# A change to a kernel

A Trainium2 kernel in Tile for eight cores. Each change is traced through the code before it is run; then its result is given, and at the end why.

## The inputs

From the reference program:

~~~python
D_MODEL = 1024
BATCH = 1
SEQ = 2048
DEPTH = 1
D_MIX = D_MODEL
ATT_HEADS = 8
HEAD_DIM = 64
D_ATT = ATT_HEADS * HEAD_DIM
D_CONV = D_MIX - D_ATT
DILATED_PATTERNS = ((128, 1), (512, 4), (2048, 16))
ROPE_THETA = 500000.0
ROT_DIM = HEAD_DIM // 4
CONV_WIDTH = 31
N_MEM = 256
XATT_HEADS = 4
XATT_HEAD_DIM = D_MODEL // XATT_HEADS
D_FF = 4 * D_MODEL
D_IN = 3 * D_ATT + 2 * D_CONV
EPS = 1e-6
NEG_INF = -1e30
kernel_name = "hybrid_dilated_swa_conformer_encoder"
_drawn_inputs = setup_float32
def setup_float32(seed: int = 0) -> dict:
    key = jax.random.key(0)
    ks = jax.random.split(key, 20)
    f32 = jnp.float32
    def w(k, shape, fan_in):
        return jax.random.normal(k, shape, f32) * (fan_in ** -0.5)
    def gain(k, shape):
        return 1.0 + 0.02 * jax.random.normal(k, shape, f32)
    return {
        "x": jax.random.normal(ks[0], (BATCH, SEQ, D_MODEL), f32),
        "mem": jax.random.normal(ks[1], (BATCH, N_MEM, D_MODEL), f32),
        "norm_mix_g": gain(ks[2], (DEPTH, D_MODEL)),
        "w_in": w(ks[3], (DEPTH, D_MODEL, D_IN), D_MODEL),
        "conv_w": w(ks[4], (DEPTH, CONV_WIDTH, D_CONV), CONV_WIDTH),
        "conv_b": 0.02 * jax.random.normal(ks[5], (DEPTH, D_CONV), f32),
        "conv_ln_g": gain(ks[6], (DEPTH, D_CONV)),
        "conv_ln_b": 0.02 * jax.random.normal(ks[7], (DEPTH, D_CONV), f32),
        "w_out": w(ks[8], (DEPTH, D_MIX, D_MODEL), D_MIX),
        "norm_x_g": gain(ks[9], (DEPTH, D_MODEL)),
        "norm_mem_g": gain(ks[10], (DEPTH, D_MODEL)),
        "w_xq": w(ks[11], (DEPTH, D_MODEL, D_MODEL), D_MODEL),
        "w_xk": w(ks[12], (DEPTH, D_MODEL, D_MODEL), D_MODEL),
        "w_xv": w(ks[13], (DEPTH, D_MODEL, D_MODEL), D_MODEL),
        "w_xo": w(ks[14], (DEPTH, D_MODEL, D_MODEL), D_MODEL),
        "norm_mlp_g": gain(ks[15], (DEPTH, D_MODEL)),
        "w_up": w(ks[16], (DEPTH, D_MODEL, D_FF), D_MODEL),
        "w_down": w(ks[17], (DEPTH, D_FF, D_MODEL), D_FF),
        "norm_final_g": gain(ks[18], (D_MODEL,)),
    }
def setup_float32(seed=0):
    import zlib
    import numpy as np
    out = dict(_drawn_inputs(seed))
    spreads = {}
    factors = {'norm_mix_g': 5.658,
     'conv_b': 3.518,
     'conv_ln_g': 5.356,
     'conv_ln_b': 6.51,
     'norm_x_g': 8.0,
     'norm_mem_g': 8.0,
     'norm_mlp_g': 9.89,
     'norm_final_g': 8.463}
    for name, (base, spread) in spreads.items():
        noise = np.random.default_rng([zlib.crc32(name.encode()), seed]).standard_normal(out[name].shape)
        drawn = base * np.exp(spread * noise) if base else spread * noise
        out[name] = __import__('jax').numpy.asarray(drawn.astype(out[name].dtype))
    for name, factor in factors.items():
        out[name] = (out[name] * factor).astype(out[name].dtype)
    return out
def setup_inputs():
    return {k: jnp.asarray(v).astype(jnp.bfloat16) for k, v in setup_float32(0).items()}
~~~

## The kernel

This version passes the check below. Parts that the changes do not touch are left out, as marked.

~~~python
import math
import ml_dtypes
import numpy as np
import concourse.bass as bass
from concourse import mybir
from concourse.libnrt import PhysicalAddress
from concourse.replica_groups import get_dma_mask_from_physical, logical_to_physical_core_id
from concourse.kernels.custom_comms.mesh import tile_mesh_allgather_device, tile_mesh_alltoall_device
BF = mybir.dt.bfloat16
F32 = mybir.dt.float32
HF = mybir.dt.float16
AF = mybir.ActivationFunctionType
ALU = mybir.AluOpType
AX = mybir.AxisListType
G = [list(range(8))]
EPS = 1e-6
NEG = -1e30
ALL = ("core_a", "core_b", "hbm")
def input_shard_spec():
    return {
        "conv_w": (None, None, ALL),
        "conv_b": (None, ALL),
        "mem": (None, "hbm", None),
        "w_xq": (None, None, ("core_a", "core_b")),
        "w_xk": (None, None, ("core_a", "core_b")),
        "w_xv": (None, None, ("core_a", "core_b")),
        "w_xo": (None, ("core_a", "core_b"), None),
    }
def off_of(p):
    return 64 * (p // 64) + 2 * (p % 32) + (p % 64) // 32
def make_consts():
# ... lines 32 to 36 left out
    def band(rel):
        return np.where((rel >= 0) & (rel <= 128), 0.0, NEG)
    m1 = band(koff[None, :] - off[:, None])
    m2 = band(w[None, :] - p[:, None])
    m3 = np.where(np.abs(p[None, :] - p[:, None]) <= 64, 0.0, NEG)
    first, last = w[None, :] < 64, w[None, :] >= 192
    masks["m1"] = m1
    masks["m1F"] = np.where(first, NEG, m1)
    masks["m1L"] = np.where(last, NEG, m1)
    masks["m2"] = m2
    masks["m2F"] = np.where(first, NEG, m2)
    masks["m2L"] = np.where(last, NEG, m2)
    masks["m3"] = m3
    def dup(m, h, other=None):
        r = m[64 * h:64 * h + 64]
        return np.concatenate([r, r if other is None else other[64 * h:64 * h + 64]], 0)
    for h in range(2):
        masks[f"h1{h}"] = dup(m1, h)
        masks[f"h2{h}"] = dup(m2, h)
        masks[f"h3{h}"] = dup(m3, h)
    masks["h1F"] = dup(masks["m1F"], 0, m1)
    masks["h1L"] = dup(m1, 1, masks["m1L"])
    masks["h2F"] = dup(masks["m2F"], 0)
    masks["h2L"] = dup(masks["m2L"], 1)
    cols["ident"] = np.eye(128)
    cols["ident2"] = (p[:, None] % 64 == np.arange(64)[None, :]) * 1.0
    R = np.zeros((128, 128))
# ... lines 64 to 78 left out
    for gi, grp in enumerate((cols, masks)):
        at = 0
        for k, v in grp.items():
            pos[k] = (gi, at, v.shape[1])
            at += v.shape[1]
        arrs.append(np.concatenate(list(grp.values()), axis=1).astype(ml_dtypes.bfloat16))
    half = 8
    freqs = (500000.0 ** (-np.arange(0, 16, 2, dtype=np.float32) / 16)).astype(np.float32)
# ... lines 87 to 93 left out
def kernel(tc, ins, outs):
    nc = tc.nc
    PE, ACT, DVE, POOL, SP = nc.tensor, nc.scalar, nc.vector, nc.gpsimd, nc.sync
# ... lines 97 to 101 left out
    def bcast(ap, axis, n):
        a = ap.unsqueeze(axis)
        shp = list(a.shape)
        shp[axis] = n
        return a.to_broadcast(shp)
    with (
        tc.sbuf_pool(name="pers", bufs=1) as P,
        tc.sbuf_pool(name="wts", bufs=4) as WT,
        tc.psum_pool(name="ps", bufs=4) as PS,
        tc.manual_schedule(engines={mybir.EngineType.PE, mybir.EngineType.Activation, mybir.EngineType.Pool}),
    ):
        def ps_s(name="s", dt=F32, cols=512):
            return PS.tile([128, cols], dt, name=name, tag="s", bufs=4)
        def ps_o(name="o", dt=F32, cols=512):
            return PS.tile([128, cols], dt, name=name, tag="o", bufs=4)
        early_cm = tc.sbuf_pool(name="early", bufs=1)
        E = early_cm.__enter__()
        x_cm = tc.sbuf_pool(name="xpool", bufs=1)
        X = x_cm.__enter__()
        wz = P.tile([128, 512], BF, name="wz")
        DVE.memset(wz[:], 0.0)
        ones2 = P.tile([128, 128], BF, name="ones2")
# ... lines 124 to 126 left out
        win = X.tile([128, 5, 8, 64], BF, name="win")
        wsrc = ins["w_in"][0]
        order = [1, 0, 2, 4, 3]
        def load_win(j):
            ACT.dma_start(
                out=win[:, j],
                in_=wsrc[:, bass.ds(pid_a * 64 + 512 * j, 64)].rearrange("(k p) n -> p k n", p=128),
            )
        load_win(order[0])
        ACT.preload_act_table_set("natural_log_exp_and_others")
        def warm(n, cols=512):
            wp = ps_o("warm")
            for _ in range(n):
                PE.matmul(wp[:, 0:cols], lhsT=wz[:, 0:128], rhs=wz[:, 0:cols], start=True, stop=True)
        warm(20)
        gcol = P.tile([128, 5, 8], BF, name="gcol")
        def wtile(name):
            return WT.tile([128, 8, 1024], BF, name=name, tag="w", bufs=4)
# ... lines 145 to 147 left out
        def load_x(nb, e):
            SP.dma_start_transpose(out=xb[e][nb], in_=xv[e][nb * 256:(nb + 1) * 256, :])
# ... lines 150 to 154 left out
        C = [P.tile([128, c.shape[1]], BF, name=f"consts{i}") for i, c in enumerate(carr)]
# ... lines 156 to 158 left out
        def cc(key):
            g, a, n = cpos[key]
            return C[g][:, a:a + n]
        ident = cc("ident")
        ident2 = cc("ident2")
        identh = P.tile([128, 128], HF, name="identh")
        tabs = X.tile([128, 2, 1024], F32, name="tabs")
        POOL.memset(tabs[:, 0, :], 1.0)
        POOL.memset(tabs[:, 1, :], 0.0)
        vs = E.tile([128, 1280], HF, name="vs")
        kr = E.tile([128, 1280], HF, name="kr")
        U = E.tile([128, 1040], HF, name="U")
# ... lines 171 to 173 left out
        T34 = E.tile([128, 34], BF, name="T34")
# ... lines 175 to 178 left out
        cwr = E.tile([31, 128], BF, name="cwr")
        cb = E.tile([128, 1], BF, name="cb")
        lng = E.tile([128, 2, 8], BF, name="lng")
# ... lines 182 to 186 left out
        cbf = E.tile([128, 1], F32, name="cbf")
        POOL.tensor_copy(cbf[:], cb[:])
        SP.dma_start(out=C[1][:], in_=cdram[1][:, :])
        memT = E.tile([128, 8, 128], BF, name="memT")
        SP.dma_start_transpose(out=memT[:], in_=ins["mem"][0])
        wqT = E.tile([128, 2, 1024], BF, name="wqT")
        SP.dma_start_transpose(out=wqT[:], in_=ins["w_xq"][0])
        wkv = E.tile([128, 2, 8, 256], BF, name="wkv")
        for i, nm in enumerate(("w_xk", "w_xv")):
            SP.dma_start(out=wkv[:, i], in_=ins[nm][0].rearrange("(k p) n -> p k n", p=128))
        wxo = E.tile([128, 2, 1024], BF, name="wxo")
        SP.dma_start(out=wxo[:], in_=ins["w_xo"][0].rearrange("(k p) n -> p k n", p=128))
        gfin = P.tile([128, 1024], BF, name="gfin")
        gfq = P.tile([128, 256], BF, name="gfq")
        quad = P.tile([128, 128], F32, name="quad")
# ... lines 202 to 208 left out
        def load_wo(i):
            for e in range(2):
                SP.dma_start(
                    out=wo[i][64 * e:64 * e + 64],
                    in_=ins["w_out"][0][512 * i:512 * i + 512, :].rearrange("(r d) n -> d r n", d=64),
                )
        load_wo(1)
        def load_w(name, src, gate=None):
            t = wtile(name)
            v = src.rearrange("(k p) n -> p k n", p=128)
            for hh in range(2):
                if gate is not None and gate[hh] is not None:
                    hold(t[:, 4 * hh, 0:1], gate[hh])
                SP.dma_start(out=t[:, 4 * hh:4 * hh + 4, :], in_=v[:, 4 * hh:4 * hh + 4, :])
            return t
        def hold(dst, after):
            ACT.copy(dst, after[:, 0:1])
        epsc = P.tile([128, 4], F32, name="epsc")
# ... lines 227 to 230 left out
        def power(dst, ss, col):
            POOL.tensor_scalar(dst, ss, 1.0 / 1024, EPS, ALU.mult, ALU.add)
            POOL.tensor_tensor(dst, dst, epsc[:, col:col + 1].to_broadcast([128, dst.shape[1]]), op=ALU.pow)
        def scale_win(j):
            DVE.tensor_tensor(win[:, j].bitcast(HF), win[:, j], bcast(gcol[:, 0, :], 2, 64), op=ALU.mult)
        scale_win(order[0])
        rbc = X.tile([128, 1024], F32, name="rbc")
        sqp_cm = tc.sbuf_pool(name="sq", bufs=2)
        SQ = sqp_cm.__enter__()
        qs = X.tile([128, 1024], HF, name="qs")
        ks = X.tile([128, 1024], HF, name="ks")
        av = X.tile([128, 1024], HF, name="av")
        tg = X.tile([128, 1024], HF, name="tg")
        qr = E.tile([128, 1024], HF, name="qr")
        s2t = {}
        def squares(nb, es=(0, 1)):
            for e in es:
                sq = SQ.tile([128, 8, 256], HF, name="sq")
                ACT.activation(sq[:], xb[e][nb], AF.Square, scale=1.0 / 16)
                s4 = SQ.tile([128, 4, 256], HF, name="s4")
                DVE.tensor_tensor(s4[:], sq[:, 0:4, :], sq[:, 4:8, :], op=ALU.add)
                s2t[e, nb] = SQ.tile([128, 2, 256], HF, name="s2", tag="s2", bufs=4)
                DVE.tensor_tensor(s2t[e, nb][:], s4[:, 0:2, :], s4[:, 2:4, :], op=ALU.add)
        def proj(pt, j, nb):
            cs = slice(256 * (nb % 2), 256 * (nb % 2) + 256)
            for k in range(8):
                for e in range(2):
                    PE.matmul(
                        pt[64 * e:64 * e + 64, cs], lhsT=win[:, j, k, :].bitcast(HF), rhs=xb[e][nb][:, k, :],
                        start=(k == 0), stop=(k == 7), skip_group_check=True,
                    )
        def rms(hf):
# ... lines 263 to 272 left out
            lt = SQ.tile([128, 512], F32, name="lt", bufs=1)
            ACT.activation(lt[:], ssp[:], AF.Ln, scale=0.25, bias=epsc[:, 0:1])
            ACT.activation(rbc[:, hs], lt[:], AF.Exp, scale=-0.5)
        def evac_qk(hf, pj):
            hs = slice(512 * hf, 512 * hf + 512)
            DVE.tensor_tensor(ks[:, hs], pj[1][:], rbc[:, hs], op=ALU.mult)
            DVE.scalar_tensor_tensor(qs[:, hs], pj[0][:], 0.125, rbc[:, hs], ALU.mult, ALU.mult)
        def rope(hf, which=(0, 1)):
            hs = slice(512 * hf, 512 * hf + 512)
            for src, dst, o in [((ks, kr, 128), (qs, qr, 0))[w_] for w_ in which]:
                rp = ps_s("rp")
                PE.matmul(rp[:], lhsT=cc("rot"), rhs=src[:, hs], start=True, stop=True)
                t1 = SQ.tile([128, 512], F32, name="t1")
                POOL.tensor_tensor(t1[:], src[:, hs], tabs[:, 0, hs], op=ALU.mult)
                t2 = SQ.tile([128, 512], F32, name="t2", bufs=1)
                DVE.tensor_tensor(t2[:], rp[:], tabs[:, 1, hs], op=ALU.mult)
                DVE.tensor_tensor(dst[:, o + 512 * hf:o + 512 * hf + 512], t1[:], t2[:], op=ALU.add)
        def evac_g(hf, pj):
            hs = slice(512 * hf, 512 * hf + 512)
            DVE.scalar_tensor_tensor(tg[:, hs], pj[4][:], -1.0, rbc[:, hs], ALU.mult, ALU.mult)
            DVE.tensor_scalar(tg[:, hs], tg[:, hs], 80.0, None, ALU.min)
        def gate_g(hf):
            hs = slice(512 * hf, 512 * hf + 512)
            gl = SQ.tile([128, 512], F32, name="gl", bufs=1)
            ACT.activation(gl[:], tg[:, hs], AF.Exp)
            ACT.activation(gl[:], gl[:], AF.Ln, bias=epsc[:, 3:4])
            ACT.activation(tg[:, hs], gl[:], AF.Exp, scale=-1.0)
            DVE.tensor_tensor(U[:, 8 + 512 * hf:520 + 512 * hf], tg[:, hs], av[:, hs], op=ALU.mult)
        def evac_va(hf, pj):
            hs = slice(512 * hf, 512 * hf + 512)
            DVE.tensor_tensor(vs[:, 128 + 512 * hf:640 + 512 * hf], pj[2][:], rbc[:, hs], op=ALU.mult)
            DVE.tensor_tensor(av[:, hs], pj[3][:], rbc[:, hs], op=ALU.mult)
# ... lines 305 to 342 left out
        D = E.tile([128, 34, 64], BF, name="D")
# ... lines 344 to 356 left out
        rope(1, (1,))
        proj(pj1[3], 3, 3)
        D_cps = ps_o("cp")
        for s in range(5):
            PE.matmul(D_cps[:], lhsT=D[:, 2 * s:2 * s + 2, :].rearrange("p a b -> p (a b)"), rhs=U[:, s:s + 512], start=(s == 0), stop=False)
        evac_g(1, pj1)
        evac_va(1, pj1)
        gate_g(1)
        sqp_cm.__exit__(None, None, None)
        x_cm.__exit__(None, None, None)
        y_cm = tc.sbuf_pool(name="ypool", bufs=1, reuse_waits="tile")
        Y = y_cm.__enter__()
        qn = E.tile([128, 16, 2, 32], HF, name="qn")
        kn = E.tile([128, 18, 2, 32], HF, name="kn")
        vn = E.tile([128, 18, 2, 32], HF, name="vn")
        for t in (kn, vn):
            POOL.memset(t[0:64, 0], 0.0)
            POOL.memset(t[64:128, 17], 0.0)
        def blocks(dst, src):
            for e in range(2):
                for h in range(2):
                    rows, er = slice(64 * h, 64 * h + 64), slice(64 * e, 64 * e + 64)
                    o = 1 if h == 0 else 0
                    b0 = 0 if h == 0 else 15
                    POOL.tensor_copy(dst[rows, o:o + 17, e, :], src[er, 128 + 32 * b0:128 + 32 * b0 + 544].rearrange("p (b i) -> p b i", i=32))
        blocks(kn, kr)
        for e in range(2):
            for h in range(2):
                POOL.tensor_copy(qn[64 * h:64 * h + 64, :, e, :], qr[64 * e:64 * e + 64, 512 * h:512 * h + 512].rearrange("p (b i) -> p b i", i=32))
        blocks(vn, vs)
        qnf = qn[:].rearrange("p b e i -> p (b e i)")
        knf = kn[:].rearrange("p b e i -> p (b e i)")
        vnf = vn[:].rearrange("p b e i -> p (b e i)")
        junk_cm = tc.sbuf_pool(name="junk", bufs=2)
        J = junk_cm.__enter__()
        cy = Y.tile([128, 1024], HF, name="cy")
        V1 = E.tile([128, 17, 64], HF, name="V1")
        V2 = E.tile([128, 2, 5, 128], HF, name="V2")
        V3 = E.tile([128, 8, 128], HF, name="V3")
        msq = Y.tile([128, 8, 128], HF, name="msq")
        memg = Y.tile([128, 8, 128], F32, name="memg")
        memn = Y.tile([128, 8, 128], HF, name="memn")
        mrl = E.tile([128, 128], F32, name="mrl")
        kvT = Y.tile([128, 4, 128], HF, name="kvT")
        gmo = Y.tile([128, 1024], HF, name="gmo")
        mmo = Y.tile([128, 1024], HF, name="mmo")
        gm = WT.tile([128, 8, 8, 128], HF, name="gm", tag="w", bufs=4)
        mm_ = WT.tile([128, 8, 1024], HF, name="mm", tag="w", bufs=4)
        cr = P.tile([128, 8, 128], HF, name="cr")
        def fill_v3():
            vt = ps_o("vt", HF, 1024)
            for r8 in range(8):
                PE.transpose(vt[:, 128 * r8:128 * r8 + 128], vs[:, 128 + r8:128 + r8 + 8 * 127 + 1:8], identh)
            ACT.copy(V3[:].rearrange("p a b -> p (a b)"), vt[:])
        def fill_v2(r2):
            vt = ps_o("vt", HF, 1024)
            for j in range(5):
                st = 128 + 2 * (128 * j - 64) + r2
                PE.transpose(vt[:, 128 * j:128 * j + 128], vs[:, st:st + 255:2], identh)
            ACT.copy(V2[:, r2].rearrange("p a b -> p (a b)"), vt[:, 0:640])
        def fill_v1(h):
            vt = ps_o("vt", HF, 1024)
            js = list(range(0, 9)) if h == 0 else list(range(9, 17))
            for i, j in enumerate(js):
                kc = (2 * j - 16 * h) * 64
                PE.transpose(vt[:, 64 * i:64 * i + 64], vnf[64 * h:64 * h + 64, kc:kc + 128], identh[64 * h:64 * h + 64, 64 * h:64 * h + 64])
            ACT.copy(V1[:, js[0]:js[0] + len(js), :].rearrange("p a b -> p (a b)"), vt[:, 0:64 * len(js)])
        cps = {0: D_cps}
        def fill_conv(hf, s0, s1):
            if hf not in cps:
                cps[hf] = ps_o("cp")
            for s in range(s0, s1):
                o0 = 8 + 512 * hf + (s - 8)
                PE.matmul(cps[hf][:], lhsT=D[:, 2 * s:2 * s + 2, :].rearrange("p a b -> p (a b)"), rhs=U[:, o0:o0 + 512], start=(s == 0), stop=(s == 16))
            if s1 == 17:
                ACT.activation(cy[:, 512 * hf:512 * hf + 512], cps[hf][:], AF.Identity, bias=cbf[:])
        def prep_mem():
            ACT.activation(msq[:], memT[:], AF.Square, scale=1.0 / 16)
            POOL.tensor_tensor(memg[:], memT[:], bcast(gcol[:, 3, :], 2, 128), op=ALU.mult)
        def fill_ms():
            mp = ps_o("mp")
            for k in range(8):
                PE.matmul(mp[:, 0:128], lhsT=ones2[:], rhs=msq[:, k, :], start=(k == 0), stop=(k == 7))
            ACT.activation(mrl[:], mp[:, 0:128], AF.Ln, scale=0.25, bias=epsc[:, 0:1])
            ACT.activation(mrl[:], mrl[:], AF.Exp, scale=-0.5)
            POOL.tensor_tensor(memn[:], memg[:], bcast(mrl[:], 1, 8), op=ALU.mult)
        def fill_kv(i):
            if i == 0:
                cps["kv"] = ps_o("kp")
            kp = cps["kv"]
            for d in range(2):
                o = 256 * i + 128 * d
                for k in range(8):
                    PE.matmul(kp[:, o:o + 128], lhsT=wkv[:, i, k, 128 * d:128 * d + 128], rhs=memn[:, k, :], start=(k == 0), stop=(k == 7), skip_group_check=True)
            if i == 1:
                ACT.activation(kvT[:, 0:2].rearrange("p a b -> p (a b)"), kp[:, 0:256], AF.Copy, scale=1.0 / 16)
                ACT.copy(kvT[:, 2:4].rearrange("p a b -> p (a b)"), kp[:, 256:512])
        def fill_g(hf):
            gp = ps_o("gp")
            for k in range(4):
                for d in range(2):
                    kk = 4 * hf + k
                    PE.matmul(gp[:, 128 * k:128 * k + 128], lhsT=wqT[:, d, 128 * kk:128 * kk + 128], rhs=kvT[:, d, :], start=(d == 0), stop=(d == 1), skip_group_check=True)
            ACT.copy(gmo[:, 512 * hf:512 * hf + 512], gp[:])
        def fill_m(hf):
            mp = ps_o("mp2")
            for d in range(2):
                PE.matmul(mp[:], lhsT=kvT[:, 2 + d, :], rhs=wxo[:, d, 512 * hf:512 * hf + 512], start=(d == 0), stop=(d == 1))
            ACT.copy(mmo[:, 512 * hf:512 * hf + 512], mp[:])
        m1 = E.tile([128, 16], F32, name="m1")
        m2 = E.tile([128, 16], F32, name="m2")
        m3 = E.tile([128, 16], F32, name="m3")
        def rowmax(ps_ap, mask, mcol):
            n = mask.shape[1]
            jt = J.tile([128, 256], BF, name="jt")
            DVE.tensor_tensor_reduce(
                out=jt[:, 0:n], in0=ps_ap, in1=mask, scale=1.0, scalar=-3.0e38,
                op0=ALU.add, op1=ALU.max, accum_out=mcol,
            )
        def p3_cols(t, o, e, r8):
            return t[64 * e:64 * e + 64, o + r8:o + r8 + 8 * 127 + 1:8]
        def p2_cols(t, o, e, r2, a0, n):
            st = o + 2 * a0 + r2
            return t[64 * e:64 * e + 64, st:st + 2 * (n - 1) + 1:2]
        def max3(g3):
            sp = [ps_s("a3"), ps_s("a3")]
            for i in range(4):
                r8 = 4 * g3 + i
                for e in range(2):
                    PE.matmul(sp[e][:, 128 * i:128 * i + 128], lhsT=p3_cols(qr, 0, e, r8), rhs=p3_cols(kr, 128, e, r8), start=True, stop=True, skip_group_check=True)
            for e in range(2):
                for i in range(4):
                    r8 = 4 * g3 + i
                    rowmax(sp[e][:, 128 * i:128 * i + 128], cc("m3"), m3[:, 2 * r8 + e:2 * r8 + e + 1])
        def max2(r2, cp):
            sp = [ps_s("a2"), ps_s("a2")]
            for i in range(2):
                c = 2 * cp + i
                for e in range(2):
                    PE.matmul(sp[e][:, 256 * i:256 * i + 256], lhsT=p2_cols(qr, 0, e, r2, 128 * c, 128), rhs=p2_cols(kr, 128, e, r2, 128 * c - 64, 256), start=True, stop=True, skip_group_check=True)
            for e in range(2):
                for i in range(2):
                    c = 2 * cp + i
                    col = (2 * r2 + e) * 4 + c
                    mk = cc("m2F") if c == 0 else cc("m2L") if c == 3 else cc("m2")
                    rowmax(sp[e][:, 256 * i:256 * i + 256], mk, m2[:, col:col + 1])
        def max1(ip):
            sp = [ps_s("a1"), ps_s("a1")]
            for i in range(2):
                for h in range(2):
                    Tl = 2 * ip + i
                    kc = (2 * Tl) * 64
                    PE.matmul(sp[h][:, 256 * i:256 * i + 256], lhsT=qnf[64 * h:64 * h + 64, 128 * Tl:128 * Tl + 128], rhs=knf[64 * h:64 * h + 64, kc:kc + 256], start=True, stop=True, skip_group_check=True)
            for h in range(2):
                for i in range(2):
                    T = 8 * h + 2 * ip + i
                    mk = cc("m1F") if T == 0 else cc("m1L") if T == 15 else cc("m1")
                    rowmax(sp[h][:, 256 * i:256 * i + 256], mk, m1[:, T:T + 1])
        max3(0)
        max3(1)
        fill_conv(0, 5, 9)
        m3b = E.tile([128, 16], BF, name="m3b")
        DVE.tensor_copy(m3b[:], m3[:])
        A3 = Y.tile([128, 128], BF, name="A3")
        for b in range(2):
            POOL.tensor_tensor(
                A3[:, 64 * b:64 * b + 64].rearrange("p (e x i) -> p e x i", e=2, x=4),
                bcast(m3b[:].rearrange("p (i e) -> p e i", e=2), 2, 4),
                cc("s3")[:, 64 * b:64 * b + 64].rearrange("p (e x i) -> p e x i", e=2, x=4),
                op=ALU.mult,
            )
        prep_mem()
        xown = P.tile([128, 2, 1024], BF, name="xown")
        ACT.dma_start(out=xown[:], in_=x[bass.ds(pid_a * 256, 256), :].rearrange("(p e) d -> p e d", e=2))
        max2(0, 0)
        fill_ms()
        fill_conv(0, 9, 13)
        max2(0, 1)
        fill_conv(0, 13, 17)
        max2(1, 0)
        fill_conv(1, 0, 5)
        max2(1, 1)
        fill_conv(1, 5, 10)
        m2b = E.tile([128, 16], BF, name="m2b")
        DVE.tensor_copy(m2b[:], m2[:])
        A2 = Y.tile([128, 4, 128], BF, name="A2")
        for c in range(4):
            for b in range(2):
                POOL.tensor_tensor(
                    A2[:, c, 64 * b:64 * b + 64].rearrange("p (e x i) -> p e x i", e=2, x=16),
                    bcast(m2b[:].rearrange("p (i e c) -> p c e i", e=2, c=4)[:, c], 2, 16),
                    cc("s2")[:, 64 * b:64 * b + 64].rearrange("p (e x i) -> p e x i", e=2, x=16),
                    op=ALU.mult,
                )
        max1(0)
        fill_conv(1, 10, 14)
        max1(1)
        fill_conv(1, 14, 17)
        fill_kv(0)
        hold(wo[0][:, 0, 0:1], cy)
        load_wo(0)
        with nc.allow_non_contiguous_dma(reason="small gain vectors"):
            SP.dma_start(out=gcol[:, 2, :], in_=ins["norm_mlp_g"][0].rearrange("(k p) -> p k", p=128))
        for q in range(4):
            SP.dma_start(out=gfq[32 * q:32 * q + 32, :], in_=ins["norm_final_g"][256 * q:256 * q + 256].unsqueeze(0).to_broadcast([32, 256]))
        SP.dma_start(out=gfin[:], in_=ins["norm_final_g"][:].unsqueeze(0).to_broadcast([128, 1024]))
        tile_mesh_alltoall_device(tc, cr[:], cy[:].rearrange("p (s n) -> p s n", s=8), replica_groups=G)
        max1(2)
        fill_kv(1)
        fill_v3()
        max1(3)
        pm = ps_s("pm")
        PE.matmul(pm[:, 0:16], lhsT=A3[:], rhs=cc("b3"), start=True, stop=True, skip_group_check=True)
        for c in range(4):
            PE.matmul(pm[:, 16 + 4 * c:20 + 4 * c], lhsT=A2[:, c, :], rhs=cc("b2"), start=True, stop=True, skip_group_check=True)
        fill_v2(0)
        fill_v2(1)
        fill_v1(0)
        fill_v1(1)
        fill_g(0)
        fill_g(1)
        uc = Y.tile([128, 8, 128], HF, name="uc")
        usq = Y.tile([128, 8, 128], HF, name="usq")
        crs = E.tile([128, 128], F32, name="crs")
        z0 = Y.tile([128, 8, 128], HF, name="z0")
        zz = Y.tile([128, 8, 128], HF, name="zz")
        zc = Y.tile([128, 8, 128], HF, name="zc")
        zl = Y.tile([128, 8, 128], F32, name="zl")
        sg = Y.tile([128, 8, 128], HF, name="sg")
        cs_ = Y.tile([128, 8, 128], HF, name="cs")
        lnf = E.tile([128, 2, 8], F32, name="lnf")
        mu = E.tile([128, 128], HF, name="mu")
        crh = E.tile([128, 128], HF, name="crh")
        POOL.tensor_copy(lnf[:], lng[:])
        def ln_mean():
            mean = ps_s("mean")
            for r in range(8):
                PE.matmul(mean[:, 0:128], lhsT=cc("lnm"), rhs=cr[:, r, :], start=(r == 0), stop=(r == 7))
            ACT.copy(mu[:], mean[:, 0:128])
            POOL.tensor_tensor(uc[:], cr[:], bcast(mu[:], 1, 8), op=ALU.subtract)
        def ln_sq():
            DVE.scalar_tensor_tensor(usq[:], uc[:], 1.0 / 256, uc[:], ALU.mult, ALU.mult)
        def ln_var():
            var = ps_s("var")
            for r in range(8):
                PE.matmul(var[:, 0:128], lhsT=cc("lnm"), rhs=usq[:, r, :], start=(r == 0), stop=(r == 7))
            ACT.activation(crs[:], var[:, 0:128], AF.Ln, scale=256.0, bias=epsc[:, 0:1])
            ACT.activation(crh[:], crs[:], AF.Exp, scale=-0.5)
            for hh, eng in enumerate((DVE, POOL)):
                hs = slice(4 * hh, 4 * hh + 4)
                eng.tensor_tensor(z0[:, hs], uc[:, hs], bcast(crh[:], 1, 4), op=ALU.mult)
                for r in range(4 * hh, 4 * hh + 4):
                    eng.tensor_scalar(zz[:, r, :], z0[:, r, :], lnf[:, 0, r:r + 1], lnf[:, 1, r:r + 1], ALU.mult, ALU.add)
                eng.tensor_scalar(zc[:, hs], zz[:, hs], -80.0, None, ALU.max)
            gcc.wait_inc(gcc.sems[0], incs[0], acquire=[gma])
            gcc.wait_inc(gcc.sems[1], incs[1], acquire=[mm_[:]])
            gcm.__exit__(None, None, None)
        def ln_s(hh, step):
            hs = slice(4 * hh, 4 * hh + 4)
            if step == 0:
                ACT.activation(zl[:, hs], zc[:, hs], AF.Exp, scale=-1.0)
            elif step == 1:
                ACT.activation(zl[:, hs], zl[:, hs], AF.Ln, bias=epsc[:, 3:4])
            else:
                ACT.activation(sg[:, hs], zl[:, hs], AF.Exp, scale=-1.0)
                DVE.tensor_tensor(cs_[:, hs], sg[:, hs], zz[:, hs], op=ALU.mult)
        m1b = E.tile([128, 16], BF, name="m1b")
        pmx = E.tile([128, 16], F32, name="pmx")
        DVE.tensor_copy(pmx[:], pm[:, 0:16])
        mm = E.tile([128, 16], F32, name="mm")
        DVE.tensor_tensor(mm[:], pmx[:], pm[:, 16:32], op=ALU.max)
        DVE.tensor_copy(m1b[:], m1[:])
        M1b = E.tile([128, 16], BF, name="M1b")
        DVE.tensor_tensor(M1b[:], m1b[:], mm[:], op=ALU.max)
        ln_mean()
        B3 = Y.tile([128, 16, 8], BF, name="B3")
        DVE.tensor_tensor(B3[:], bcast(M1b[:], 2, 8), bcast(cc("u3"), 1, 16), op=ALU.mult)
        B2 = Y.tile([128, 16, 32], BF, name="B2")
        DVE.tensor_tensor(B2[:], bcast(M1b[:], 2, 32), bcast(cc("u2"), 1, 16), op=ALU.mult)
        pm2 = ps_s("pm2")
        M32 = E.tile([128, 48], F32, name="M32")
        for h in range(2):
            for e in range(2):
                PE.matmul(pm2[64 * e:64 * e + 64, 8 * h:8 * h + 8], lhsT=B3[:, 8 * h:8 * h + 8, :].rearrange("p a b -> p (a b)"), rhs=cc("c3")[:, e:16:2], start=True, stop=True, skip_group_check=True)
        for c in range(4):
            for h in range(2):
                for e in range(2):
                    o = 16 + (2 * c + h) * 2
                    PE.matmul(pm2[64 * e:64 * e + 64, o:o + 2], lhsT=B2[:, 4 * c + 2 * h:4 * c + 2 * h + 2, :].rearrange("p a b -> p (a b)"), rhs=cc("c2")[:, e:4:2], start=True, stop=True, skip_group_check=True)
        for b in range(2):
            for z in range(2):
                PE.matmul(pm2[64 * z:64 * z + 64, 32 + 8 * b:40 + 8 * b], lhsT=ident[:, 64 * b:64 * b + 64], rhs=M1b[:, 8 * z:8 * z + 8], start=True, stop=True, skip_group_check=True)
        DVE.tensor_copy(M32[:], pm2[:, 0:48])
        gma = gm[:].rearrange("p r k n -> p r (k n)")
        gcm = tc.collective(replica_groups=G, shared_outs=[gma, mm_[:]], sems=2)
        gcc = gcm.__enter__()
        incs = [gcc.remote_dma_broadcast_einops(gma, gmo[:], remote_sem=gcc.sems[0], repeat="R P F -> S P R F")]
        warm(2)
        num, den = [], []
        def open_sums():
            fill_m(0)
            fill_m(1)
            incs.append(gcc.remote_dma_broadcast_einops(mm_[:], mmo[:], remote_sem=gcc.sems[1], repeat="R P F -> S P R F"))
            for lst, nm in ((num, "num"), (den, "den")):
                lst.extend([ps_o(nm), ps_o(nm)])
        wflip = [0]
        def wprep(masks, mcols):
            wt = J.tile([128, 2, 256], BF, name="wt", tag="wt", bufs=10)
            for h in range(2):
                n = masks[h].shape[1]
                eng = DVE
                wflip[0] += 1
                eng.tensor_scalar(wt[:, h, 0:n], masks[h], M32[:, mcols[h]:mcols[h] + 1], None, ALU.subtract)
            return wt
        def mask_add(sp, o, wt, ko):
            for h in range(2):
                for z in range(2):
                    zr = slice(64 * z, 64 * z + 64)
                    PE.matmul(sp[z][:, o + 64 * h:o + 64 * h + 64], lhsT=wt[zr, h, ko:ko + 128], rhs=ident2[zr], start=False, stop=True, skip_group_check=True)
        def pv(e, bank, cols, V, rhs, st):
            PE.matmul(num[bank][64 * e:64 * e + 64, cols], lhsT=V, rhs=rhs, start=st, stop=True, skip_group_check=True)
        def dv(e, bank, cols, rhs, st):
            PE.matmul(den[bank][64 * e:64 * e + 64, cols], lhsT=ones, rhs=rhs, start=st, stop=True, skip_group_check=True)
        def exps(sp):
            ptile = []
            for z in range(2):
                pt = J.tile([128, 512], HF, name="pt", tag="pt", bufs=6)
                ACT.activation(pt[:], sp[z][:], AF.Exp)
                ptile.append(pt)
            return ptile
        def stage3(g3):
            sp = [ps_s("b3"), ps_s("b3")]
            ws = {}
            for i in range(4):
                r8 = 4 * g3 + i
                ws[i] = wprep([cc("h30"), cc("h31")], [r8, 8 + r8])
            for i in range(4):
                r8 = 4 * g3 + i
                for e in range(2):
                    PE.matmul(sp[e][:, 128 * i:128 * i + 128], lhsT=p3_cols(kr, 128, e, r8), rhs=p3_cols(qr, 0, e, r8), start=(i == 0), stop=False, skip_group_check=True)
            for i in range(4):
                mask_add(sp, 128 * i, ws[i], 0)
            return exps(sp)
        def out3(g3, pt):
            for i in range(4):
                r8 = 4 * g3 + i
                for bk in range(2):
                    cols = slice(r8, r8 + 8 * 63 + 1, 8)
                    for e in range(2):
                        pv(e, bk, cols, V3[:, r8, 64 * e:64 * e + 64], pt[e][:, 128 * i + 64 * bk:128 * i + 64 * bk + 64], r8 == 0)
                    for e in range(2):
                        dv(e, bk, cols, pt[e][:, 128 * i + 64 * bk:128 * i + 64 * bk + 64], r8 == 0)
# ... lines 709 to 724 left out
        def out2(r2, cp, pt):
            for i in range(2):
                c = 2 * cp + i
                st = 256 * (c % 2) + r2
                cols = slice(st, st + 255, 2)
                for jj in range(2):
                    o = 256 * i + 128 * jj
                    for e in range(2):
                        pv(e, c // 2, cols, V2[:, r2, c + jj, 64 * e:64 * e + 64], pt[e][:, o:o + 128], False)
                    for e in range(2):
                        dv(e, c // 2, cols, pt[e][:, o:o + 128], False)
# ... lines 736 to 752 left out
        def out1(ip, pt):
            for h in range(2):
                for i in range(2):
                    Tl = 2 * ip + i
                    cols = slice(64 * Tl, 64 * Tl + 64)
                    T = 8 * h + Tl
# ... lines 759 to 771 left out
        att = Y.tile([128, 1024], HF, name="att")
        def normalise():
            lts = [J.tile([128, 512], F32, name="dl", tag="dl", bufs=2) for _ in range(2)]
            for bk in range(2):
                ACT.activation(lts[bk][:], den[bk][:], AF.Ln)
                for q in range(2):
                    qs_ = slice(256 * q, 256 * q + 256)
                    ACT.activation(lts[bk][:, qs_], lts[bk][:, qs_], AF.Exp, scale=-1.0)
                    o = 512 * bk + 256 * q
                    DVE.tensor_tensor(att[:, o:o + 256], num[bk][:, qs_], lts[bk][:, qs_], op=ALU.mult)
            return lts[1]
        prev = None
        for ji, (st, ou, args) in enumerate(jobs):
            pt = st(*args)
            if prev is not None:
                prev[0](*prev[1], prev[2])
            if ji in steps:
                for fn in steps[ji]:
                    fn()
            prev = (ou, args, pt)
        prev[0](*prev[1], prev[2])
        lt_last = normalise()
        ln_s(1, 1)
        ln_s(1, 2)
        ar = P.tile([128, 8, 128], HF, name="ar")
        wup = [load_w(f"wup{i}", ins["w_up"][0][:, 1024 * i:1024 * i + 1024], gate=(lt_last, None) if i == 0 else None) for i in range(4)]
        tile_mesh_alltoall_device(tc, ar[:], att[:].rearrange("p (s n) -> p s n", s=8), replica_groups=G)
        hp = [[ps_s("hp"), ps_s("hp")] for _ in range(2)]
        h1 = P.tile([128, 2, 1024], HF, name="h1")
        def h1_out(nh):
            for e in range(2):
                (DVE.tensor_copy if e == 0 else ACT.copy)(h1[:, e, 512 * nh:512 * nh + 512], hp[e][nh][:])
        def out_mm(src, w, nh, rs_, last):
            for r in rs_:
                for e in range(2):
                    PE.matmul(
                        hp[e][nh][:], lhsT=src[64 * e:64 * e + 64, r, :], rhs=w[64 * e:64 * e + 64, r, 512 * nh:512 * nh + 512],
                        start=False, stop=(last and r == 7), skip_group_check=True,
                    )
        for nh in range(2):
            for e in range(2):
                PE.matmul(hp[e][nh][:], lhsT=ident, rhs=xown[:, e, 512 * nh:512 * nh + 512], start=True, stop=False, skip_group_check=True)
        for hh in range(2):
            for nh in range(2):
                out_mm(cs_, wo[1], nh, range(4 * hh, 4 * hh + 4), False)
        junk_cm.__exit__(None, None, None)
        y_cm.__exit__(None, None, None)
        early_cm.__exit__(None, None, None)
        late_cm = tc.sbuf_pool(name="late", bufs=2)
        L = late_cm.__enter__()
        gcf = P.tile([128, 8], F32, name="gcf")
        POOL.tensor_copy(gcf[:], gcol[:, 2, :])
        q4 = L.tile([128, 32], F32, name="q4", bufs=1)
        POOL.tensor_tensor(q4[:], ident[:, 0:32], ident[:, 32:64], op=ALU.add)
        POOL.tensor_tensor(q4[:], q4[:], ident[:, 64:96], op=ALU.add)
        POOL.tensor_tensor(q4[:], q4[:], ident[:, 96:128], op=ALU.add)
        for q in range(4):
            POOL.tensor_copy(quad[:, 32 * q:32 * q + 32], q4[:])
        def trans_pe(h, e, half):
            tp = ps_o("tp", HF, 1024)
            for k in range(4):
                kk = 4 * half + k
                PE.transpose(tp[:, 128 * k:128 * k + 128], h[:, e, 128 * kk:128 * kk + 128], identh)
            return tp
        def trans_x(e, half):
            tp = trans_pe(h1, e, half)
            DVE.tensor_tensor(hT[e][:, 4 * half:4 * half + 4, :], tp[:, 0:512].rearrange("p (k n) -> p k n", k=4), bcast(gcol[:, 1, 4 * half:4 * half + 4], 2, 128), op=ALU.mult)
        def trans(h, e, half, hT):
            tp = trans_pe(h, e, half)
            DVE.tensor_tensor(hT[:, 4 * half:4 * half + 3, :], tp[:, 0:384].rearrange("p (k n) -> p k n", k=3), bcast(gcol[:, 2, 4 * half:4 * half + 3], 2, 128), op=ALU.mult)
            for k in range(3, 4):
                kk = 4 * half + k
                ACT.activation(hT[:, kk, :], tp[:, 128 * k:128 * k + 128], AF.Copy, scale=gcf[:, kk:kk + 1])
        def row_scale(h, e, col):
            jk = L.tile([128, 1024], BF, name="jk", bufs=2)
            ss = L.tile([128, 1], F32, name="ss", bufs=6)
            rs = L.tile([128, 1], F32, name="rs", bufs=6)
            ACT.activation(jk[:], h[:, e, :], AF.Square, accum_out=ss[:])
            power(rs[:], ss[:], col)
            return rs
        ss1 = [L.tile([128, 2], F32, name="ss1") for _ in range(2)]
        def h1_squares(nh):
            for e in range(2):
                jk = L.tile([128, 1024], BF, name="jk", bufs=2)
                ACT.activation(jk[:, 0:512], h1[:, e, 512 * nh:512 * nh + 512], AF.Square, accum_out=ss1[e][:, nh:nh + 1])
                if nh == 1:
                    rs1[e] = L.tile([128, 1], F32, name="rs", bufs=6)
                    POOL.tensor_tensor(ss1[e][:, 0:1], ss1[e][:, 0:1], ss1[e][:, 1:2], op=ALU.add)
                    power(rs1[e][:], ss1[e][:, 0:1], 1)
        hT = [L.tile([128, 8, 128], HF, name="hT") for _ in range(2)]
        rs1 = [None, None]
        pr = [L.tile([128, 4, 256], HF, name="pr") for _ in range(2)]
        pn = [L.tile([128, 4, 256], HF, name="pn") for _ in range(2)]
        nm = [L.tile([128, 4], F32, name="nm") for _ in range(2)]
        dn = [L.tile([128, 4], F32, name="dn") for _ in range(2)]
        rd = [L.tile([128, 4], F32, name="rd") for _ in range(2)]
        h2 = L.tile([128, 2, 1024], HF, name="h2", bufs=1)
        scs = {}
        def x_g(e, half, hh):
            if half == 0:
                scs[e, hh] = ps_s("sc")
            for k in range(4 * half, 4 * half + 4):
                PE.matmul(scs[e, hh][:].rearrange("p (r n) -> p r n", r=4), lhsT=hT[e][:, k, :], rhs=gm[:, 4 * hh:4 * hh + 4, k, :], start=(k == 0), stop=(k == 7), skip_group_check=True)
        def x_s(e, hh):
            sc = scs[e, hh]
            hc = slice(2 * hh, 2 * hh + 2)
            DVE.reduce_max(nm[e][:, hc], sc[:].rearrange("p (a b) -> p a b", a=2), axis=AX.X)
            DVE.tensor_scalar(nm[e][:, hc], nm[e][:, hc], rs1[e][:], -1.0, ALU.mult, ALU.mult)
            for i in range(2):
                hd = 2 * hh + i
                ACT.activation(pr[e][:, hd, :], sc[:, 256 * i:256 * i + 256], AF.Exp, bias=nm[e][:, hd:hd + 1], scale=rs1[e][:], accum_out=dn[e][:, hd:hd + 1])
            DVE.reciprocal(rd[e][:, hc], dn[e][:, hc])
            for i in range(2):
                hd = 2 * hh + i
                DVE.tensor_scalar(pn[e][:, hd, :], pr[e][:, hd, :], rd[e][:, hd:hd + 1], None, ALU.mult)
        pT = [L.tile([128, 8, 128], HF, name="pT") for _ in range(2)]
        tps = {}
        def x_t(e, hh):
            if hh == 0:
                tps[e] = ps_o("ptp", HF, 1024)
            for hd in (2 * hh, 2 * hh + 1):
                for t in range(2):
                    o = 256 * hd + 128 * t
                    PE.transpose(tps[e][:, o:o + 128], pn[e][:, hd, 128 * t:128 * t + 128], identh)
            (ACT.copy if hh else DVE.tensor_copy)(pT[e][:, 4 * hh:4 * hh + 4, :].rearrange("p a b -> p (a b)"), tps[e][:, 512 * hh:512 * hh + 512])
        def x_o(e, nh):
            xp = ps_s("xp")
            for k in range(8):
                PE.matmul(xp[:], lhsT=pT[e][:, k, :], rhs=mm_[:, k, 512 * nh:512 * nh + 512], start=(k == 0), stop=(k == 7))
            DVE.tensor_tensor(h2[:, e, 512 * nh:512 * nh + 512], xp[:], h1[:, e, 512 * nh:512 * nh + 512], op=ALU.add)
        warm(3)
        out_mm(ar, wo[0], 0, range(8), True)
        h1_out(0)
        h1_squares(0)
        out_mm(ar, wo[0], 1, range(4), True)
        trans_x(0, 0)
        out_mm(ar, wo[0], 1, range(4, 8), True)
        h1_out(1)
        h1_squares(1)
        trans_x(1, 0)
        x_g(0, 0, 0)
        trans_x(0, 1)
        x_g(0, 0, 1)
        trans_x(1, 1)
        x_g(0, 1, 0)
        x_s(0, 0)
        x_g(0, 1, 1)
        x_s(0, 1)
        x_g(1, 0, 0)
        x_g(1, 0, 1)
        x_t(0, 0)
        x_g(1, 1, 0)
        x_s(1, 0)
        x_t(0, 1)
        x_g(1, 1, 1)
        x_s(1, 1)
        x_o(0, 0)
        x_t(1, 0)
        x_o(0, 1)
        x_t(1, 1)
        mT = [L.tile([128, 8, 128], HF, name="mT") for _ in range(2)]
        trans(h2, 0, 0, mT[0])
        x_o(1, 0)
        trans(h2, 0, 1, mT[0])
        x_o(1, 1)
        rs2 = [None, None]
        rs2[0] = row_scale(h2, 0, 2)
        wdn = [load_w(f"wdn{i}", ins["w_down"][0][1024 * i:1024 * i + 1024, :]) for i in range(4)]
        hid = [L.tile([128, 32, 128], BF, name=f"hid{e}", bufs=1) for e in range(2)]
        def mlp_up(fc, e, only):
            for hf in (only,):
                up = ps_s("up")
                for ff in range(4):
                    f = 4 * hf + ff
                    for k in range(8):
                        PE.matmul(up[:, 128 * ff:128 * ff + 128], lhsT=wup[fc][:, k, 128 * f:128 * f + 128], rhs=mT[e][:, k, :], start=(k == 0), stop=(k == 7), skip_group_check=True)
                rl = L.tile([128, 512], BF, name="rl", bufs=3)
                ACT.activation(rl[:], up[:], AF.Relu)
                f0 = 8 * fc + 4 * hf
                DVE.tensor_tensor(hid[e][:, f0:f0 + 4, :].rearrange("p a b -> p (a b)"), up[:], rl[:], op=ALU.mult)
        mlp_up(0, 0, 0)
        trans(h2, 1, 0, mT[1])
        trans(h2, 1, 1, mT[1])
        mlp_up(0, 0, 1)
        rs2[1] = row_scale(h2, 1, 2)
# ... lines 957 to 961 left out
        ga0 = L.tile([128, 8, 1024], BF, name="ga0", bufs=1)
        gac = [L.tile([128, 8, 256], BF, name=f"gac{c}", bufs=1) for c in range(4)]
        def gather0(ci, dst_tile, ob, dst_rows):
            for arm in tc.SwitchCoreId([mybir.EngineType.Pool, mybir.EngineType.SP], n=128):
# ... lines 966 to 969 left out
                cc_.remote_dma(
                    dst_tile[:, me, :], ob[:], remote_sem=cc_.sems[ci], pid=root.pnc, routing_id=arm.pa.rid,
                    dma_engine_mask=masks_[me],
                )
                if me == 0:
                    cc_.wait_inc(cc_.sems[ci], sum(bin(m).count("1") for m in masks_), acquire=[dst_tile[:]])
                    for o_, i_ in dst_rows(dst_tile):
                        SP.dma_start(out=o_, in_=i_)
        h2s = L.tile([128, 4, 256], HF, name="h2s", bufs=1)
        rs2s = L.tile([128, 4], F32, name="rs2s", bufs=1)
        with nc.allow_non_contiguous_dma(reason="row scales"):
            for q in range(4):
                for c in range(4):
                    SP.dma_start(out=h2s[32 * q:32 * q + 32, c, :], in_=h2[32 * c:32 * c + 32, 1, 256 * q:256 * q + 256])
                    SP.dma_start(out=rs2s[32 * q:32 * q + 32, c:c + 1], in_=rs2[1][32 * c:32 * c + 32, :])
        cc_cm = tc.collective(replica_groups=G, shared_outs=[ga0[:]] + [g[:] for g in gac], sems=5)
        cc_ = cc_cm.__enter__()
        ov = out.rearrange("(r p e) d -> e p r d", r=8, e=2)
        h3 = L.tile([128, 1024], F32, name="h3", bufs=1)
# ... lines 989 to 994 left out
        jk = L.tile([128, 1024], BF, name="jk", bufs=2)
        ss = L.tile([128, 1], F32, name="ss", bufs=6)
        rs = L.tile([128, 1], F32, name="rs", bufs=6)
        ACT.activation(jk[:], h3[:], AF.Square, accum_out=ss[:])
        power(rs[:], ss[:], 1)
        ob = L.tile([128, 1024], BF, name="ob", bufs=1)
        DVE.scalar_tensor_tensor(ob[:], h3[:], rs[:], gfin[:], ALU.mult, ALU.mult)
        gather0(0, ga0, ob, lambda t: [(ov[0], t[:])])
        def down_chunk(c, dc, fs):
            for f in fs:
                for q in range(4):
                    PE.matmul(
                        dc[32 * q:32 * q + 32, 0:256], lhsT=hid[1][:, f, 32 * c:32 * c + 32], rhs=wdn[f // 8][:, f % 8, 256 * q:256 * q + 256],
                        start=(f == 0), stop=(f == 31), skip_group_check=True,
                    )
        def chunk_h3(c, dc):
            h3c = L.tile([128, 256], F32, name="h3c", bufs=2)
            DVE.scalar_tensor_tensor(h3c[:], dc[:, 0:256], rs2s[:, c:c + 1], h2s[:, c, :], ALU.mult, ALU.add)
            jc = L.tile([128, 256], BF, name="jc", bufs=2)
            sc_ = L.tile([128, 1], F32, name="sc_", bufs=2)
            ACT.activation(jc[:], h3c[:], AF.Square, accum_out=sc_[:])
            return h3c, sc_
        def chunk_out(c, h3c, sc_):
            sp_ = ps_s("ssum")
            PE.matmul(sp_[:, 0:1], lhsT=quad[:], rhs=sc_[:], start=True, stop=True)
            rc = L.tile([128, 2], F32, name="rc", bufs=2)
            ACT.activation(rc[:, 0:1], sp_[:, 0:1], AF.Ln, scale=1.0 / 1024, bias=epsc[:, 0:1])
            ACT.activation(rc[:, 1:2], rc[:, 0:1], AF.Exp, scale=-0.5)
            oc = L.tile([128, 256], BF, name="oc", bufs=4)
            DVE.scalar_tensor_tensor(oc[:], h3c[:], rc[:, 1:2], gfq[:], ALU.mult, ALU.mult)
            gather0(1 + c, gac[c], oc, lambda t, c=c: [(ov[1][32 * c:32 * c + 32, :, 256 * q:256 * q + 256], t[32 * q:32 * q + 32]) for q in range(4)])
# ... lines 1026 to 1033 left out
        chunk_out(*done)
        cc_cm.__exit__(None, None, None)
        late_cm.__exit__(None, None, None)
~~~

## The check

Each version is built for the chip and then run in the instruction-level simulator with its race detector on. The run must end, and the outputs must be finite and agree with the reference within bounds. A version can fail by a data race, a semaphore race, a deadlock, NaN or inf, wrong values, a read of memory that it has not written, or a refusal by the build. The simulator fills memory that was never written with NaN and refuses most reads of bytes that still belong to an earlier tile. Tile gives a tile its slot at its first write; tiles of one tag take their slots in the order in which the code first writes them, while other ready work may be reordered; a deadlock over slots is found when the kernel is built. The race detector takes semaphore waits and drains, with what follows from them, as order. Queue order serves between TensorE's matmuls and transposes, except in the row-tile case below; on another engine it does not order a compute instruction's write after an earlier compute instruction's read, whatever the distance. It also counts as data races, when nothing orders them, two engines on one PSUM bank and 32-partition quadrant, reads included; two matmuls from different row tiles of one tiling mode into one bank and quadrant; and two Pool instructions in which different Q7 cores both read or both write the same 16 partitions, the cores being counted from each operand's start partition. A wait on an engine's compute instruction covers its earlier compute instructions. Most reads of SBUF or PSUM bytes last written under another tensor's name are refused, padding included.

## Change 1, to the kernel above

~~~diff
--- before.py
+++ after.py
@@ -399,7 +399,7 @@
         mrl = E.tile([128, 128], F32, name="mrl")
         kvT = Y.tile([128, 4, 128], HF, name="kvT")
         gmo = Y.tile([128, 1024], HF, name="gmo")
-        mmo = Y.tile([128, 1024], HF, name="mmo")
+        mmo = P.tile([128, 1024], HF, name="mmo")
         gm = WT.tile([128, 8, 8, 128], HF, name="gm", tag="w", bufs=4)
         mm_ = WT.tile([128, 8, 1024], HF, name="mm", tag="w", bufs=4)
         cr = P.tile([128, 8, 128], HF, name="cr")
@@ -564,11 +564,15 @@
         max1(2)
         fill_kv(1)
         fill_v3()
-        max1(3)
         pm = ps_s("pm")
         PE.matmul(pm[:, 0:16], lhsT=A3[:], rhs=cc("b3"), start=True, stop=True, skip_group_check=True)
         for c in range(4):
             PE.matmul(pm[:, 16 + 4 * c:20 + 4 * c], lhsT=A2[:, c, :], rhs=cc("b2"), start=True, stop=True, skip_group_check=True)
+        pmx = E.tile([128, 16], F32, name="pmx")
+        DVE.tensor_copy(pmx[:], pm[:, 0:16])
+        mm = E.tile([128, 16], F32, name="mm")
+        DVE.tensor_tensor(mm[:], pmx[:], pm[:, 16:32], op=ALU.max)
+        max1(3)
         fill_v2(0)
         fill_v2(1)
         fill_v1(0)
@@ -609,7 +613,6 @@
                     eng.tensor_scalar(zz[:, r, :], z0[:, r, :], lnf[:, 0, r:r + 1], lnf[:, 1, r:r + 1], ALU.mult, ALU.add)
                 eng.tensor_scalar(zc[:, hs], zz[:, hs], -80.0, None, ALU.max)
             gcc.wait_inc(gcc.sems[0], incs[0], acquire=[gma])
-            gcc.wait_inc(gcc.sems[1], incs[1], acquire=[mm_[:]])
             gcm.__exit__(None, None, None)
         def ln_s(hh, step):
             hs = slice(4 * hh, 4 * hh + 4)
@@ -620,14 +623,8 @@
             else:
                 ACT.activation(sg[:, hs], zl[:, hs], AF.Exp, scale=-1.0)
                 DVE.tensor_tensor(cs_[:, hs], sg[:, hs], zz[:, hs], op=ALU.mult)
-        m1b = E.tile([128, 16], BF, name="m1b")
-        pmx = E.tile([128, 16], F32, name="pmx")
-        DVE.tensor_copy(pmx[:], pm[:, 0:16])
-        mm = E.tile([128, 16], F32, name="mm")
-        DVE.tensor_tensor(mm[:], pmx[:], pm[:, 16:32], op=ALU.max)
-        DVE.tensor_copy(m1b[:], m1[:])
         M1b = E.tile([128, 16], BF, name="M1b")
-        DVE.tensor_tensor(M1b[:], m1b[:], mm[:], op=ALU.max)
+        DVE.tensor_tensor(M1b[:], m1[:], mm[:], op=ALU.max)
         ln_mean()
         B3 = Y.tile([128, 16, 8], BF, name="B3")
         DVE.tensor_tensor(B3[:], bcast(M1b[:], 2, 8), bcast(cc("u3"), 1, 16), op=ALU.mult)
@@ -648,15 +645,12 @@
                 PE.matmul(pm2[64 * z:64 * z + 64, 32 + 8 * b:40 + 8 * b], lhsT=ident[:, 64 * b:64 * b + 64], rhs=M1b[:, 8 * z:8 * z + 8], start=True, stop=True, skip_group_check=True)
         DVE.tensor_copy(M32[:], pm2[:, 0:48])
         gma = gm[:].rearrange("p r k n -> p r (k n)")
-        gcm = tc.collective(replica_groups=G, shared_outs=[gma, mm_[:]], sems=2)
+        gcm = tc.collective(replica_groups=G, shared_outs=[gma], sems=1)
         gcc = gcm.__enter__()
         incs = [gcc.remote_dma_broadcast_einops(gma, gmo[:], remote_sem=gcc.sems[0], repeat="R P F -> S P R F")]
         warm(2)
         num, den = [], []
         def open_sums():
-            fill_m(0)
-            fill_m(1)
-            incs.append(gcc.remote_dma_broadcast_einops(mm_[:], mmo[:], remote_sem=gcc.sems[1], repeat="R P F -> S P R F"))
             for lst, nm in ((num, "num"), (den, "den")):
                 lst.extend([ps_o(nm), ps_o(nm)])
         wflip = [0]
@@ -814,6 +808,12 @@
         for hh in range(2):
             for nh in range(2):
                 out_mm(cs_, wo[1], nh, range(4 * hh, 4 * hh + 4), False)
+            if hh == 0:
+                fill_m(0)
+                fill_m(1)
+                mcm = tc.collective(replica_groups=G, shared_outs=[mm_[:]], sems=1)
+                mcc = mcm.__enter__()
+                inc_m = mcc.remote_dma_broadcast_einops(mm_[:], mmo[:], remote_sem=mcc.sems[0], repeat="R P F -> S P R F")
         junk_cm.__exit__(None, None, None)
         y_cm.__exit__(None, None, None)
         early_cm.__exit__(None, None, None)
@@ -908,6 +908,8 @@
         out_mm(ar, wo[0], 1, range(4, 8), True)
         h1_out(1)
         h1_squares(1)
+        mcc.wait_inc(mcc.sems[0], inc_m, acquire=[mm_[:]])
+        mcm.__exit__(None, None, None)
         trans_x(1, 0)
         x_g(0, 0, 0)
         trans_x(0, 1)
~~~

### Trace

**Step 1. The hunks.**
- `mmo` goes from pool `Y` to pool `P`, 2048 bytes per partition either way.
- `max1(3)` moves below the `pm` matmuls, and `pmx` and `mm` are made there (PSUM tag "s", 4 slots).
- `gcc.wait_inc(gcc.sems[1], ...)` leaves `ln_var`.
- `m1b` is dropped, so `M1b` takes `m1` directly.
- The `gcm` collective loses `mm_[:]` and its second semaphore.
- `open_sums` loses `fill_m(0)`, `fill_m(1)` and the broadcast of `mmo` (PSUM tag "o").
- After the `hh == 0` half of the `wo[1]` matmuls come `fill_m(0)`, `fill_m(1)`, a new collective `mcm` over `mm_[:]` and its broadcast (tag "o" in PSUM, tag "w" in SBUF).
- The wait on `mcc.sems[0]` and the exit of `mcm` come after `h1_squares(1)`.

**Step 2. `mmo` in `P`.** The send now reads `mmo` after `y_cm.__exit__`. Would the late pool overwrite it? `P` stays open for the whole program, so `L` cannot take those bytes. `fill_m` writes columns 0:512 and 512:1024 with `ACT.copy`, which covers all 1024 columns that the broadcast reads. The growth is 2 KiB and the total cannot be formed from the printed lines.

**Step 3. `pm` before `max1(3)`.** The tag "s" order becomes `max1(2)` with two tiles, `pm` with one, and `max1(3)` with two. The second `max1(3)` tile needs the slot of the first `max1(2)` tile, which the `rowmax` calls of `max1(2)` free; nothing there needs `max1(3)`. `pm` is read by `pmx` and by `mm`. The second of these has one PSUM input, `pm[:, 16:32]`, and one SBUF input, `pmx`, which respects the Trainium skill's limit of one PSUM tensor input per VectorE instruction (PSUM page). `A3` and `A2` are written before `max1(0)`. Columns 0:16 and 16:32 are all written: c = 0 gives 16:20 and c = 3 gives 28:32. This move holds.

**Step 4. `M1b` without `m1b`.** Does a value change? Before, it was bf16(max(bf16(m1), mm)); now it is bf16(max(m1, mm)). Rounding is monotone, so both equal max(bf16(m1), bf16(mm)). Are all 16 columns of `m1` written? T = 8h + 2ip + i runs over 0, 1, 8, 9 for ip = 0, over 4, 5, 12, 13 for ip = 2 and ends with 6, 7, 14, 15 for ip = 3. All are written before `M1b`. Both inputs are float32 in SBUF and the output is bf16. The result is the same.

**Step 5. The first collective.** With `sems=1` only `gcc.sems[0]` and `incs[0]` remain, and `ln_var` waits on exactly those. No reference to `gcc.sems[1]` or `incs[1]` survives in the printed lines. The counts agree.

**Step 6. `fill_m` at its new place.** Tag "o" first writes there follow `num`, `num`, `den`, `den`. The two `mp2` tiles need `num` and `den` slots, which `normalise` frees with its `DVE.tensor_tensor` and `ACT.activation` reads; `normalise` stands earlier in the code and needs nothing from `fill_m`. `kvT` (in `Y`) and `wxo` (in `E`) are still open, since `y_cm` and `early_cm` exit below the loop. The hp sums in tag "s" are in other banks. No fault in PSUM.

**Step 7. The slot of `mm_`.** `mm_` is `WT.tile(..., tag="w", bufs=4)`, and a tile takes its slot at its first write. Where is that now? Before, it was the `gcm` collective and the broadcast in `open_sums`, ahead of `normalise`. Both are gone. The first write is now `mcc.remote_dma_broadcast_einops(mm_[:], mmo[:], ...)`, or the entry of `mcm` just above it.

What other "w" tiles come ahead of it? Between the old place and the new one stands `wup = [load_w(f"wup{i}", ...) for i in range(4)]`, and `load_w` calls `wtile`, which is tag "w", bufs 4. The first write of `wup0` is `hold(t[:, 0, 0:1], gate[0])` on ACT; those of `wup1` to `wup3` are `SP.dma_start`. All four precede `mcm` in the code, and `gm` precedes them.

The allocation of `wo` is in lines left out, so it is not guessed at; both cases are counted.

Case a, `wo` in tag "w". The order of these tiles is wo1, wo0, gm, wup0, wup1, wup2, wup3, mm_:
- wo1, wo0 and gm take three slots and wup0 takes the fourth, which used to be that of `mm_`.
- wup1 takes the slot that wo1 leaves after the `cs_` matmuls.
- wup2 takes the slot of wo0 after the `ar` matmuls.
- wup3 takes the slot of gm after the last `x_g(1, 1, 1)`.
- mm_ is the last of these; the four slots now hold wup0 to wup3.

Case b, `wo` elsewhere. gm, wup0, wup1 and wup2 fill the four slots, wup3 waits for gm, and mm_ again finds only wup0 to wup3.

Either way `mm_` can start only when one `wup` tile is released.

**Step 8. When is a `wup` tile released?** Its readers are the matmuls in `mlp_up`, the first being `mlp_up(0, 0, 0)`, with `rhs=mT[e][:, k, :]`. `mT[0]` is written by `trans(h2, 0, 0, mT[0])`, which transposes `h2`. `h2[:, 0, 0:512]` is written in `x_o(0, 0)` from `xp`, the product with `rhs=mm_[:, k, 0:512]`. That read needs the broadcast into `mm_`. So the chain closes: the write of `mm_` waits for the release of wup0, which waits for `mlp_up`, then `mT`, `h2`, `x_o` and the write of `mm_`.

Can reordering break it? Tiles of one tag are first written in the code's order, so `mm_` cannot slip ahead of the `wup` loads though SP is not a manually ordered engine. `wup0` is also opened by an ACT copy on a manually ordered queue. PE is ordered too, with `x_o` ahead of every `mlp_up`. No schedule escapes.

**Step 9. Is the release tied sooner on another path?** Wup3 itself needs gm freed, and `x_g(1, 1, 1)` stands ahead of every `x_o` in PE order. That side need not close by itself; the cycle of step 8 suffices, and it does not depend on it.

**Step 10. The wait after `h1_squares(1)`.** `mcc.wait_inc(..., inc_m, acquire=[mm_[:]])` pairs with the one broadcast on the one semaphore, and `mcm` exits before `cc_cm` is entered. It precedes the first `x_o`, which is the first reader of `mm_`, so with a slot it would be ordered. It cannot be reached with data while `mm_` has none.

**Step 11. Weighing.** The arithmetic edits, the `pm` move and the PSUM slots hold. The 2 KiB of `P` is a small unknown. The moved first write of `mm_` behind four `wup` tiles in a tag of four slots is a circular wait on every schedule and is met when the kernel is built. The forecast is a deadlock over the "w" slots.

Verdict before the run: it deadlocks (chance of passing: 3 in 100).

### Result

The version deadlocked.

~~~text
concourse.bass_interp.DeadlockException: Deadlock detected!
Tile wup3_1847 (needed by I-1848, InstDMACopy from kernel.py::222) is waiting for a slot of tag 'w' of pool 'wts' (bufs=4); all of that tag's slots are held by gm_735, wup0_1837, wup1_1841, wup2_1844.
If the tiles on a line above must be live at the same time, raise bufs= for their tag or give some of them another tag.
Core 0, ins I-1889, InstRemoteDMABroadcastHostgenTriggerAnt from kernel.py::815 deadlocked waiting for instruction I-1848, InstDMACopy from kernel.py::222 to start in instruction I-1889
Core 0, ins I-1890, InstRegisterAlu from kernel.py::815 deadlocked waiting for instruction I-1889, InstRemoteDMABroadcastHostgenTriggerAnt from kernel.py::815 to start in instruction I-1890
Core 0, ins I-1891, InstRemoteDMABroadcastHostgenTriggerAnt from kernel.py::816 deadlocked waiting for instruction I-1889, InstRemoteDMABroadcastHostgenTriggerAnt from kernel.py::815 to complete in instruction I-1891
Core 0, ins I-1891, InstRemoteDMABroadcastHostgenTriggerAnt from kernel.py::816 deadlocked waiting for instruction I-1848, InstDMACopy from kernel.py::222 to start in instruction I-1891
Core 0, ins I-1891, InstRemoteDMABroadcastHostgenTriggerAnt from kernel.py::816 deadlocked waiting for instruction I-1890, InstRegisterAlu from kernel.py::815 to start in instruction I-1891
Core 0, ins I-1915, InstTensorCopy from kernel.py::823 deadlocked waiting for instruction I-1891, InstRemoteDMABroadcastHostgenTriggerAnt from kernel.py::816 to start in instruction I-1915
Core 0, ins I-1917, InstTensorTensor from kernel.py::825 deadlocked waiting for instruction I-1915, InstTensorCopy from kernel.py::823 to start in instruction I-1917
Core 0, ins I-1918, InstTensorTensor from kernel.py::826 deadlocked waiting for instruction I-1917, InstTensorTensor from kernel.py::825 to complete in instruction I-1918
[cut]
~~~

## Trying a fix

The message has `wup3_1847` (I-1848) waiting for a "w" slot while `gm_735`, `wup0_1837`, `wup1_1841` and `wup2_1844` hold all four. I-1889, line 815, the entry of `mcm`, waits for I-1848 to start, since first writes of one tag keep code order. I-1915 and I-1917 stand behind it. Steps 7 and 8 found `mm_` placed too late; the ring already closes through `gm`, which step 9 left open: `gm` is read until `x_g(1, 1, 1)`, behind `x_t(0, 0)` on PE, which needs `x_s`, hence `rs1` from `power` on Pool, queued after the `mcm` entry. Moving the broadcast out of `open_sums` set this off. `mm_` must get its slot without `gm` being released. Loading only `wup0` ahead supplies that, keeps its gate, and needs no fifth slot or nested collective.

~~~diff
--- before.py
+++ after.py
@@ -789,5 +789,5 @@
         ln_s(1, 2)
         ar = P.tile([128, 8, 128], HF, name="ar")
-        wup = [load_w(f"wup{i}", ins["w_up"][0][:, 1024 * i:1024 * i + 1024], gate=(lt_last, None) if i == 0 else None) for i in range(4)]
+        wup = [load_w("wup0", ins["w_up"][0][:, 0:1024], gate=(lt_last, None))]
         tile_mesh_alltoall_device(tc, ar[:], att[:].rearrange("p (s n) -> p s n", s=8), replica_groups=G)
         hp = [[ps_s("hp"), ps_s("hp")] for _ in range(2)]
@@ -815,4 +815,5 @@
                 mcc = mcm.__enter__()
                 inc_m = mcc.remote_dma_broadcast_einops(mm_[:], mmo[:], remote_sem=mcc.sems[0], repeat="R P F -> S P R F")
+                wup.extend([load_w(f"wup{i}", ins["w_up"][0][:, 1024 * i:1024 * i + 1024]) for i in range(1, 4)])
         junk_cm.__exit__(None, None, None)
         y_cm.__exit__(None, None, None)
~~~

The order becomes `gm`, `wup0`, `mm_`, `wup1`, `wup2`, `wup3`. If `wo` shares the tag, as is likely, `mm_` needs only the slot of `wo[1]`, freed by the `cs_` matmuls, which need nothing from Pool behind the entry. Otherwise `mm_` is third of four. `wup2` and `wup3` can follow `gm` and `mm_`, all before their own `mlp_up` calls. No bytes are added. What remains is a fault hidden so far, in the 2 KiB of `mmo` or the new collective. Chance of passing: 83 in 100.

The patched version passed the check.

The run confirms that giving `mm_` its slot behind `wup0` alone cures the deadlock; the patched version was not run on a chip. It keeps the change, but the loads of `wup1` to `wup3` lose the chance to start before the `mcm` entry. "Moving the broadcast out of `open_sums`" names the wrong line: the `gcm` entry, which listed `mm_[:]`, came first. "As is likely" rests on left-out lines: where `wo` is allocated is not printed, and the pass does not settle it.

## Why change 1 failed

The rule is given with the check: tiles of one tag are first written in the order in which the code writes them. Before change 1, the `gcm` entry listed `mm_[:]` and so gave it its slot ahead of every `wup` tile. The first writes of the `wup` tiles are on ACT (`wup0`) and SP, so one that waited for a slot did not hold Pool; `rs1` could still be made and `gm` released.

On a chip. The build stops while the instructions are being ordered, so no program exists and nothing reaches a chip.

The trace in hindsight. The forecast was right. Step 7 decided it: `mm_` comes after four `wup` tiles in a tag of four. The cycle met is not that of step 8, however; it closes one tile earlier, on the side that step 9 left with "That side need not close by itself". Step 8's own cycle, through `mlp_up`, was not reached by the run.

Step 2, "The send now reads `mmo` after `y_cm.__exit__`", is false as to issue: the broadcast stands in `if hh == 0:`, ahead of that exit.

Step 7 counted two cases for `wo`, and the holders do not settle which holds: in case a, wo1 and wo0 can already have passed their slots to wup1 and wup2, which leaves the same four holders.

The patched version passed with `mmo` in `P`, the `pm` move, the direct use of `m1` and the separate `mcm` collective all kept, so those edits raised nothing.

To carry over. When a change delays the first write of a tile in a shared tag, list that tag's first writes in code order. Then check whether a release that the delayed tile, or a tile ahead of it, still waits for needs the delayed write itself or work queued behind it on a manually ordered engine.
